# A change to a kernel

A Trainium2 kernel in Tile for eight cores. Each change is traced through the code before it is run; then its result is given, and at the end why.

## The inputs

From the reference program:

~~~python
D_MODEL = 1024
BATCH = 1
SEQ = 256
DEPTH = 1
DEC_BATCH = 1
DEC_SEQ = 1024
PAST_LEN = 128
N_ATT_HEADS = 16
N_KV_GROUPS = 4
ATT_HEAD_DIM = D_MODEL // N_ATT_HEADS
ATT_WIDTH = N_ATT_HEADS * ATT_HEAD_DIM
KV_WIDTH = N_KV_GROUPS * ATT_HEAD_DIM
WINDOW = 128
BLOCK = 128
N_MLSTM_HEADS = 4
MLSTM_WIDTH = D_MODEL
MLSTM_HEAD_DIM = MLSTM_WIDTH // N_MLSTM_HEADS
CHUNK = 128
FORGET_BIAS = 3.0
D_FF = 2816
CONV_WIDTH = 3
EPS = 1e-6
SPLIT_SIZES = (ATT_WIDTH, KV_WIDTH, KV_WIDTH,
               MLSTM_WIDTH, MLSTM_WIDTH, MLSTM_WIDTH, MLSTM_WIDTH,
               2 * N_MLSTM_HEADS, 2 * N_MLSTM_HEADS, 2 * D_MODEL)
IN_WIDTH = int(sum(SPLIT_SIZES))
SPLIT_POINTS = tuple(int(c) for c in np.cumsum(SPLIT_SIZES)[:-1])
kernel_name = "hybrid_bidir_mlstm_swa_encoder"
F32 = jnp.float32
_drawn_inputs = setup_float32
def setup_float32(seed: int = 0) -> dict:
    key = jax.random.key(0)
    ks = jax.random.split(key, 20)
    nrm = lambda k, shape, s: jax.random.normal(k, shape, F32) * s
    gain = lambda k, n: 1.0 + nrm(k, (DEPTH, n), 0.05)
    return {
        "x_prompt": nrm(ks[0], (BATCH, SEQ, D_MODEL), 1.0),
        "x_sample": nrm(ks[1], (DEC_BATCH, DEC_SEQ, D_MODEL), 1.0),
        "pre_mix_norm": gain(ks[2], D_MODEL),
        "w_in": nrm(ks[3], (DEPTH, D_MODEL, IN_WIDTH), D_MODEL ** -0.5),
        "b_in": nrm(ks[4], (DEPTH, IN_WIDTH), 0.02),
        "attn_sink": nrm(ks[5], (DEPTH, N_ATT_HEADS), 0.5),
        "mlstm_norm": gain(ks[6], MLSTM_WIDTH),
        "w_att_branch": nrm(ks[7], (DEPTH, ATT_WIDTH, D_MODEL), ATT_WIDTH ** -0.5),
        "w_mlstm_branch": nrm(ks[8], (DEPTH, MLSTM_WIDTH, D_MODEL), MLSTM_WIDTH ** -0.5),
        "w_out": nrm(ks[9], (DEPTH, D_MODEL, D_MODEL), D_MODEL ** -0.5),
        "post_mix_norm": gain(ks[10], D_MODEL),
        "pre_ffn_norm": gain(ks[11], D_MODEL),
        "w_ffn_up": nrm(ks[12], (DEPTH, D_MODEL, 2 * D_FF), D_MODEL ** -0.5),
        "ffn_conv_w": nrm(ks[13], (DEPTH, CONV_WIDTH, D_FF), CONV_WIDTH ** -0.5),
        "ffn_conv_b": nrm(ks[14], (DEPTH, D_FF), 0.02),
        "w_ffn_down": nrm(ks[15], (DEPTH, D_FF, D_MODEL), D_FF ** -0.5),
        "post_ffn_norm": gain(ks[16], D_MODEL),
    }
def setup_float32(seed=0):
    import zlib
    import numpy as np
    out = dict(_drawn_inputs(seed))
    spreads = {}
    factors = {'attn_sink': 7.523, 'ffn_conv_b': 4.97}
    for name, (base, spread) in spreads.items():
        noise = np.random.default_rng([zlib.crc32(name.encode()), seed]).standard_normal(out[name].shape)
        drawn = base * np.exp(spread * noise) if base else spread * noise
        out[name] = __import__('jax').numpy.asarray(drawn.astype(out[name].dtype))
    for name, factor in factors.items():
        out[name] = (out[name] * factor).astype(out[name].dtype)
    return out
def setup_inputs():
    return {k: jnp.asarray(v).astype(jnp.bfloat16) for k, v in setup_float32(0).items()}
~~~

## The kernel

This version passes the check below. Parts that the changes do not touch are left out, as marked.

~~~python
import numpy as np
import ml_dtypes
import concourse.bass as bass
from concourse import mybir
from concourse.replica_groups import get_cc_xor_peer_info, get_hbm_peer
BF = mybir.dt.bfloat16
F32 = mybir.dt.float32
ACTF = mybir.ActivationFunctionType
ALU = mybir.AluOpType
AX = mybir.AxisListType
EPS = 1e-6
BIG = 1e30
D, FF = 1024, 2816
O_AQ, O_AK, O_AV, O_MQ, O_MK, O_MV, O_MO, O_IF, O_G = 0, 1024, 1280, 1536, 2560, 3584, 4608, 5632, 5648
def input_shard_spec():
    return {}
def _consts():
    p = np.arange(128)
    eye = np.eye(128)
    ij = np.concatenate([eye, eye[:, ::-1]], axis=1).astype(ml_dtypes.bfloat16)
    dist = np.full((128, 4, 128), BIG)
    q, k = p[:, None], p[None, :]
    dist[:, 0] = np.where(k >= q, 128 + q - k, BIG)
    dist[:, 1] = np.abs(q - k)
    dist[:, 2] = np.where(q >= k, 128 + k - q, BIG)
    dist[:, 3] = np.where(q + k >= 127, 255 - q - k, BIG)
    s, t = p[:, None], p[None, :]
    cb = np.zeros((128, 1024))
    cb[:, 0:512] = dist.reshape(128, 512)
    cb[:, 512:640] = s <= t
    cb[:, 640:768] = s >= t
    cb[:, 768:896] = np.where(s > t, BIG, 0)
    cb[:, 896:1024] = np.where(s < t, BIG, 0)
    oh = np.zeros((5, 5, 128))
    for c in range(5):
        oh[c, c] = 1.0
    tab = np.zeros((8, 8))
    slopes = 2.0 ** (-8.0 * np.arange(1, 17) / 16)
    for r in range(8):
        tab[r, 0:4] = slopes[(r // 2) * 4:(r // 2) * 4 + 4]
        tab[r, 4] = r > 0
        tab[r, 5] = r == 7
    bf = ml_dtypes.bfloat16
    return ij, cb.astype(bf), oh.reshape(5, 640).astype(bf), tab.astype(np.float32)
def kernel(tc, ins, outs):
    from contextlib import ExitStack
    nc = tc.nc
    G8 = [list(range(8))]
    pid = nc.partition_id()
    a = pid % 2
    b = pid // 2
    W = {k: ins[k] for k in ins}
    xp, xs = W["x_prompt"][0], W["x_sample"][0]
    w_in, b_in = W["w_in"][0], W["b_in"][0]
    ij_np, cb_np, oh_np, tab_np = _consts()
    ij_d = nc.inline_tensor(ij_np, name="ij_c")
    cb_d = nc.inline_tensor(cb_np, name="cb_c")
    oh_d = nc.inline_tensor(oh_np, name="oh_c")
    tab_d = nc.inline_tensor(tab_np, name="tab_c")
    with ExitStack() as es:
        pool = es.enter_context(tc.sbuf_pool(name="pool", bufs=1))
        wk = es.enter_context(tc.sbuf_pool(name="wk", bufs=2))
        ring1 = es.enter_context(tc.sbuf_pool(name="ring1", bufs=5))
        esP, esA, esM = ExitStack(), ExitStack(), ExitStack()
        ps = esP.enter_context(tc.psum_pool(name="ps", bufs=1))
        pa = esA.enter_context(tc.sbuf_pool(name="pa", bufs=1, reuse_waits="tile"))
        def T(shape, dt=BF, name=None):
            return pool.tile(shape, dt, name=name)
        def TA(shape, dt=BF, name=None):
            return pa.tile(shape, dt, name=name)
        def pmm():
            return ps.tile([128, 512], F32, name="mm", tag="mm", bufs=2)
        def psc():
            return ps.tile([128, 512], F32, name="sc", tag="sc", bufs=2)
        def ptr():
            return ps.tile([128, 1024], BF, name="tr", tag="tr", bufs=2)
        def pacc():
            return ps.tile([128, 512], F32, name="acc", tag="acc", bufs=2)
        def mm(out, pairs):
            n = len(pairs)
            for i, (l, r) in enumerate(pairs):
                nc.tensor.matmul(out, lhsT=l, rhs=r, start=(i == 0), stop=(i == n - 1))
        def wch(ring=None):
            return (ring or ring1).tile([128, 8, 1024], BF, name="wch", tag="wch")
        r_att = TA([128, 384], BF, "r_att")
        r_k = TA([128, 1280], BF, "r_k")
        r_v = TA([128, 5 * 257], BF, "r_v")
        r_g = T([128, 16], F32, "r_g")
        yrA = T([128, 8, 168], BF, "yrA")
        yrM = T([128, 8, 168], BF, "yrM")
        def wslice(off, mul, n):
            return w_in[:, bass.ds(off + b * mul, n)].rearrange("(k p) c -> p k c", p=128)
        def kp(ap):
            return ap.rearrange("(k p) c -> p k c", p=128)
        wX, wA, wB = wch(), wch(), wch()
        xt = [wX[:, i, :] for i in range(5)]
        wbc = TA([128, 1024], BF, "wbc")
        perm = T([128, 128], BF, "perm")
        epsc = T([128, 1], F32, "epsc")
        nc.vector.memset(epsc[:], EPS)
        onesb = T([128, 128], BF, "onesb")
        nc.vector.memset(onesb[:], 1.0)
        warm0 = T([128, 1], F32, "warm0")
        zer = TA([128, 512], BF, "zer")
        nc.gpsimd.memset(zer[:], 0.0)
        nc.sync.dma_start(out=xt[0], in_=xp[bass.ds(a * 128, 128), :])
        nc.scalar.dma_start(out=wbc[:], in_=W["pre_mix_norm"][0:1, :].to_broadcast([128, 1024]))
        nc.scalar.activation(warm0[:], epsc[:], ACTF.Sqrt)
        nc.sync.dma_start(out=perm[:], in_=ij_d[:, bass.ds(a * 128, 128)])
        nc.sync.dma_start(out=xt[1], in_=xs[bass.ds(a * 7 * 128, 128), :])
        nc.sync.dma_start(out=wA[:, :, 0:256], in_=wslice(O_MV, 256, 256))
        bbc = TA([128, 592], BF, "bbc")
        for off, mul, n, c0 in ((O_MV, 256, 256, 0), (O_AV, 64, 64, 256), (O_MO, 256, 256, 336)):
            nc.gpsimd.dma_start(out=bbc[:, c0:c0 + n], in_=b_in[bass.ds(off + b * mul, n)].unsqueeze(0).to_broadcast([128, n]))
        nc.gpsimd.dma_start(out=bbc[:, 320:336], in_=b_in[O_IF:O_IF + 16].unsqueeze(0).to_broadcast([128, 16]))
        for i in range(1, 4):
            nc.sync.dma_start(out=xt[1 + i], in_=xs[bass.ds((a * (7 - 2 * i) + i) * 128, 128), :])
        ij = T([128, 256], BF, "ij")
        nc.sync.dma_start(out=ij[:], in_=ij_d[:])
        nc.sync.dma_start(out=wA[:, :, 256:320], in_=wslice(O_AV, 64, 64))
        nc.sync.dma_start(out=wA[:, :, 320:336], in_=kp(w_in[:, O_IF:O_IF + 16]))
        nc.sync.dma_start(out=wA[:, :, 336:400], in_=wslice(O_AK, 64, 64))
        nc.sync.dma_start(out=wA[:, :, 464:720], in_=wslice(O_AQ, 256, 256))
        prow = T([9, 128], BF, "prow")
        for off, r0 in ((O_AQ, 0), (O_MQ, 2), (O_MK, 4)):
            nc.sync.dma_start(out=prow[r0:r0 + 2, :], in_=b_in[bass.ds(off + b * 256, 256)].rearrange("(j p) -> j p", p=128))
        nc.sync.dma_start(out=prow[6:7, 0:64], in_=b_in[bass.ds(O_AK + b * 64, 64)].unsqueeze(0))
        nc.sync.dma_start(out=prow[6:7, 64:128], in_=b_in[bass.ds(O_AK + b * 64, 64)].unsqueeze(0))
        nc.sync.dma_start(out=prow[7:9, :], in_=W["mlstm_norm"][0, bass.ds(b * 256, 256)].rearrange("(j p) -> j p", p=128))
        nc.sync.dma_start(out=wB[:, :, 0:256], in_=wslice(O_MK, 256, 256))
        cb = TA([128, 1024], BF, "cb")
        nc.sync.dma_start(out=cb[:], in_=cb_d[:])
        tab = T([128, 8], F32, "tab")
        nc.sync.dma_start(out=tab[:], in_=tab_d[bass.ds(pid, 1), :].to_broadcast([128, 8]))
        sink16 = T([128, 4], BF, "sink16")
        nc.sync.dma_start(out=sink16[:], in_=W["attn_sink"][0:1, bass.ds(b * 4, 4)].to_broadcast([128, 4]))
        nc.sync.dma_start(out=wB[:, :, 256:512], in_=wslice(O_MQ, 256, 256))
        nc.sync.dma_start(out=wA[:, :, 720:976], in_=wslice(O_MO, 256, 256))
        ohb = TA([5, 640], BF, "ohb")
        nc.sync.dma_start(out=ohb[:], in_=oh_d[:])
        xo = [wX[:, 5 + h, :] for h in range(2)]
        S = pid
        S7 = 7 - S
        nc.sync.dma_start(out=xo[0][0:1, :], in_=xp[bass.ds((S * 16 + 255) % 256, 1), :])
        nc.sync.dma_start(out=xo[0][1:18, :], in_=xp[bass.ds(S * 16, 17), :])
        nc.sync.dma_start(out=xo[0][18:19, :], in_=xs[bass.ds((S * 64 + 1023) % 1024, 1), :])
        nc.sync.dma_start(out=xo[0][19:84, :], in_=xs[bass.ds(S * 64, 65), :])
        nc.sync.dma_start(out=xo[1][0:65, :], in_=xs[bass.ds(S7 * 64 + 511, 65), :])
        nc.sync.dma_start(out=xo[1][65:66, :], in_=xs[bass.ds((S7 * 64 + 576) % 1024, 1), :])
        nc.sync.dma_start(out=xo[1][66:83, :], in_=xp[bass.ds(S7 * 16 + 127, 17), :])
        nc.sync.dma_start(out=xo[1][83:84, :], in_=xp[bass.ds((S7 * 16 + 144) % 256, 1), :])
        pst = wX[:, 7, 0:128]
        r0 = 0
        for ap, n in ((b_in[O_G:O_G + 2048], 16), (W["post_mix_norm"][0], 8), (W["pre_ffn_norm"][0], 8), (W["post_ffn_norm"][0], 8),
                      (W["ffn_conv_w"][0].rearrange("t c -> (t c)"), 66), (W["ffn_conv_b"][0], 22)):
            nc.sync.dma_start(out=pst[r0:r0 + n, :], in_=ap.rearrange("(j p) -> j p", p=128))
            r0 += n
        oneb8 = T([128, 128], BF, "oneb8")
        nc.gpsimd.memset(oneb8[:], 1.0 / 128)
        I_f32 = T([128, 128], F32, "I_f32")
        half_c = T([128, 1], F32, "half_c")
        nc.vector.memset(half_c[:], -0.5)
        ones_f = TA([128, 128], F32, "ones_f")
        nc.gpsimd.memset(ones_f[:], 1.0)
        ysA = TA([128, 8, 168], BF, "ysA")
        ysM = TA([128, 8, 168], BF, "ysM")
        nc.gpsimd.memset(ysA[:], 0.0)
        nc.gpsimd.memset(ysM[:], 0.0)
        I_b = ij[:, 0:128]
        J_b = ij[:, 128:256]
        dist = cb[:, 0:512]
        mskU, mskD = cb[:, 768:896], cb[:, 896:1024]
        mL, m7 = tab[:, 4:5], tab[:, 5:6]
        hT = TA([128, 8, 640], BF, "hT")
        ss = T([128, 8], F32, "ss")
        v = TA([128, 5, 257], BF, "v")
        av = TA([128, 5, 64], BF, "av")
        gall = T([128, 5, 16], F32, "gall")
        nc.vector.memset(v[:, :, 256:257], 1.0)
        def rms_rows(x, np_, col, out, act_sqrt=True):
            junk = wk.tile([128, 1024], BF, name="junk", tag="junk", bufs=1)
            nc.scalar.activation(junk[0:np_, :], x, ACTF.Square, accum_out=ss[0:np_, col:col + 1])
            st = wk.tile([128, 2], F32, name="st", tag="st")
            if act_sqrt:
                nc.scalar.activation(st[0:np_, 0:1], ss[0:np_, col:col + 1], ACTF.Sqrt, scale=1.0 / D, bias=epsc[0:np_, :])
                nc.vector.reciprocal(st[0:np_, 1:2], st[0:np_, 0:1])
            else:
                nc.gpsimd.tensor_scalar(st[0:np_, 0:1], ss[0:np_, col:col + 1], 1.0 / D, EPS, op0=ALU.mult, op1=ALU.add)
                nc.gpsimd.tensor_tensor(st[0:np_, 1:2], st[0:np_, 0:1], half_c[0:np_, :], op=ALU.pow)
            nc.vector.scalar_tensor_tensor(out, x, st[0:np_, 1:2], wbc[0:np_, :], op0=ALU.mult, op1=ALU.mult)
        def warm_pe(n, c=512):
            pd = pmm()
            for _ in range(n):
                nc.tensor.matmul(pd[:, 0:c], lhsT=zer[:, 0:128], rhs=zer[:, 0:c], start=True, stop=True)
        hs, sts = {}, {}
        def t_sq(i):
            x = xt[i]
            st = sts[i] = wk.tile([128, 4], F32, name="st", tag="st")
            junk = wk.tile([128, 1024], BF, name="junk", tag="junk", bufs=1)
            if i == 0:
                nc.scalar.activation(junk[:, 0:512], x[:, 0:512], ACTF.Square, accum_out=st[:, 2:3])
                nc.vector.tensor_tensor_reduce(out=junk[:, 512:1024], in0=x[:, 512:1024], in1=x[:, 512:1024], scale=1.0, scalar=0.0,
                                               op0=ALU.mult, op1=ALU.add, accum_out=st[:, 3:4])
                nc.vector.tensor_tensor(ss[:, 0:1], st[:, 2:3], st[:, 3:4], op=ALU.add)
            else:
                nc.scalar.activation(junk[:], x, ACTF.Square, accum_out=ss[:, i:i + 1])
            nc.scalar.activation(st[:, 0:1], ss[:, i:i + 1], ACTF.Sqrt, scale=1.0 / D, bias=epsc[:])
        def t_xw(i, eng):
            hs[i] = wk.tile([128, 1024], BF, name="h", tag="h")
            eng.tensor_tensor(hs[i][:], xt[i], wbc[:], op=ALU.mult)
        def t_h(i):
            st, h = sts[i], hs[i]
            nc.vector.reciprocal(st[:, 1:2], st[:, 0:1])
            pts = []
            for z in range(2):
                zs = slice(z * 512, z * 512 + 512)
                nc.vector.tensor_scalar(h[:, zs], h[:, zs], st[:, 1:2], None, op0=ALU.mult)
                pt = ptr()
                for k in range(4 * z, 4 * z + 4):
                    nc.tensor.transpose(pt[:, (k % 4) * 128:(k % 4 + 1) * 128], h[:, k * 128:(k + 1) * 128], perm[:])
                pts.append(pt[:, 0:512].rearrange("p (k t) -> p k t", k=4))
            hs[i] = pts
        def t_ev(i):
            nc.scalar.copy(hT[:, 0:4, i * 128:(i + 1) * 128], hs[i][0])
            nc.vector.tensor_copy(hT[:, 4:8, i * 128:(i + 1) * 128], hs[i][1])
        pgv = {}
        def t_mv(i):
            pg = pgv[i] = pmm()
            mm(pg[:, 0:256], [(hT[:, k, i * 128:(i + 1) * 128], wA[:, k, 0:256]) for k in range(8)])
        def t_mve(i):
            nc.vector.tensor_tensor(v[:, i, 0:256], pgv[i][:, 0:256], bbc[:, 0:256], op=ALU.add)
        def t_ai(i):
            pg = pgv[10 + i] = psc()
            mm(pg[:, 0:80], [(hT[:, k, i * 128:(i + 1) * 128], wA[:, k, 256:336]) for k in range(8)])
        def t_aie(i):
            pg = pgv[10 + i]
            nc.vector.tensor_tensor(av[:, i, :], pg[:, 0:64], bbc[:, 256:320], op=ALU.add)
            nc.vector.tensor_tensor(gall[:, i, :], pg[:, 64:80], bbc[:, 320:336], op=ALU.add)
        def proj1(dst, w, c, scale, bc, c0, dve=False):
            pg = pmm()
            mm(pg[:, 0:320], [(w[:, k, c:c + 128], hT[:, k, c0:c0 + 320]) for k in range(8)])
            if dve:
                nc.vector.tensor_scalar(dst[:, c0:c0 + 320], pg[:, 0:320], scale, bcol[:, bc:bc + 1], op0=ALU.mult, op1=ALU.add)
            else:
                nc.scalar.activation(dst[:, c0:c0 + 320], pg[:, 0:320], ACTF.Identity, bias=bcol[:, bc:bc + 1], scale=scale)
        kT = TA([128, 2, 640], BF, "kT")
        akT = TA([128, 640], BF, "akT")
        aqT = TA([128, 2, 640], BF, "aqT")
        mqT = TA([128, 2, 640], BF, "mqT")
        og = TA([128, 5, 256], BF, "og")
        bcol = T([128, 9], F32, "bcol")
        mnorm = bcol[:, 7:9]
        def per_core_cols():
            pt = ptr()
            nc.tensor.transpose(pt[:, 0:9], prow[0:9, :], I_b[0:9, 0:9])
            nc.vector.tensor_scalar(bcol[:, 0:2], pt[:, 0:2], -0.125, None, op0=ALU.mult)
            nc.vector.tensor_copy(bcol[:, 2:4], pt[:, 2:4])
            nc.vector.tensor_scalar(bcol[:, 4:6], pt[:, 4:6], 0.0625, None, op0=ALU.mult)
            nc.vector.tensor_copy(bcol[:, 6:7], pt[:, 6:7])
            nc.vector.tensor_scalar(bcol[:, 7:9], pt[:, 7:9], 16.0, None, op0=ALU.mult)
            nc.gpsimd.tensor_copy(wA[:, :, 400:464], wA[:, :, 336:400])
        def p_ak(c0):
            proj1(akT[:], wA, 336, 1.0, 6, c0, c0 > 0)
        def p_aq(j, c0):
            proj1(aqT[:, j, :], wA, 464 + 128 * j, -0.125, j, c0, c0 > 0)
        gsel = T([128, 4, 5], F32, "gsel")
        fx = T([128, 4, 10], F32, "fx")
        lf = T([128, 10], F32, "lf")
        Bc = T([128, 10], F32, "Bc")
        tot = T([128, 10], F32, "tot")
        pre = T([128, 10], F32, "pre")
        u = T([128, 10], F32, "u")
        ur = T([128, 256], F32, "ur")
        scn = T([128, 256], BF, "scn")
        scd = T([128, 128], BF, "scd")
        dg = T([128, 10], F32, "dg")
        bm = T([128, 20], F32, "bm")
        cu = T([128, 10], F32, "cu")
        sg = T([128, 16], F32, "sg")
        def g0():
            for c, e in enumerate((a * 4 + b, (1 - a) * 4 + b, a * 4 + b + 8, (1 - a) * 4 + b + 8)):
                nc.vector.tensor_copy(gsel[:, c, :].unsqueeze(2), gall[:, :, bass.ds(e, 1)])
            nc.vector.tensor_scalar(fx[:, 0, :], gsel[:, 2:4, :].rearrange("p c i -> p (c i)"), 3.0, None, op0=ALU.add)
            nc.scalar.activation(fx[:, 1, :], fx[:, 0, :], ACTF.Abs)
            nc.scalar.activation(fx[:, 2, :], fx[:, 1, :], ACTF.Exp, scale=-1.0)
            nc.scalar.activation(fx[:, 3, :], fx[:, 2, :], ACTF.Ln, bias=1.0)
            nc.vector.scalar_tensor_tensor(lf[:], fx[:, 0, :], 0.0, fx[:, 3, :], op0=ALU.min, op1=ALU.subtract)
            nc.scalar.activation(fx[:, 2, 0:1], fx[:, 3, 0:1], ACTF.Exp)
        E_ = mybir.EngineType
        with tc.manual_schedule(engines={E_.PE, E_.DVE, E_.Activation}):
            warm_pe(8)
            t_sq(0)
            t_xw(0, nc.vector)
            t_sq(1)
            t_h(0)
            t_xw(1, nc.vector)
            t_ev(0)
            t_sq(2)
            t_mv(0)
            t_h(1)
            t_xw(2, nc.vector)
            t_ev(1)
            t_mve(0)
            t_sq(3)
            t_mv(1)
            t_xw(3, nc.gpsimd)
            t_h(2)
            t_ev(2)
            t_mve(1)
            t_sq(4)
            t_mv(2)
            t_ai(0)
            t_ai(1)
            t_xw(4, nc.gpsimd)
            t_h(3)
            t_aie(0)
            t_aie(1)
            t_ev(3)
            t_mve(2)
            per_core_cols()
            p_ak(0)
            t_mv(3)
            t_ai(2)
            t_h(4)
            t_ev(4)
            t_mve(3)
            t_aie(2)
        p_aq(0, 0)
        t_mv(4)
        t_mve(4)
        p_aq(1, 0)
        for i in (3, 4):
            t_ai(i)
            t_aie(i)
        g0()
        p_ak(320)
        nsink = T([128, 4], F32, "nsink")
        nc.gpsimd.tensor_scalar(nsink[:], sink16[:], -1.0, None, op0=ALU.mult)
        Dh = TA([128, 4, 512], F32, "Dh")
        for r in range(4):
            nc.gpsimd.tensor_scalar(Dh[:, r, :], dist, tab[:, r:r + 1], None, op0=ALU.mult)
        cf = TA([128, 384], F32, "cf")
        nc.gpsimd.tensor_copy(cf[:, 0:256], cb[:, 512:768])
        nc.gpsimd.tensor_copy(cf[:, 256:384], ij[:, 128:256])
        nc.gpsimd.tensor_copy(I_f32[:], ij[:, 0:128])
        triU, triD, J_f = cf[:, 0:128], cf[:, 128:256], cf[:, 256:384]
        I_f = I_f32[:]
        s_att = TA([128, 384], BF, "s_att")
        nc.gpsimd.tensor_copy(s_att[:, 0:128], akT[:, 0:128])
        nc.gpsimd.tensor_copy(s_att[:, 128:256], akT[:, 512:640])
        nc.gpsimd.tensor_copy(s_att[:, 256:320], av[:, 0, :])
        nc.gpsimd.tensor_copy(s_att[:, 320:384], av[:, 4, :])
        oR = [None, None]
        esC = ExitStack()
        cc = esC.enter_context(tc.collective(
            replica_groups=G8,
            shared_outs=[r_att[:], r_k[:], r_v[:], r_g[:], yrA[:], yrM[:]],
            sems=6))
        def pair_send(sem, sends):
            for arm in tc.SwitchCoreId([mybir.EngineType.Pool], n=128):
                pr = get_hbm_peer(arm.pa)
                to = dict(pid=pr.peer_pid, routing_id=pr.peer_routing_id, dma_engine_mask=pr.peer_dma_mask)
                for dst, src in sends:
                    cc.remote_dma(dst, src, remote_sem=cc.sems[sem], **to)
            cc.wait_inc(cc.sems[sem], 16 * len(sends), acquire=[d for d, _ in sends])
        p_aq(0, 320)
        p_aq(1, 320)
        def chunk(src3, ring=None):
            t = wch(ring)
            nc.sync.dma_start(out=t[:], in_=src3)
            return t
        wg = [chunk(kp(w_in[:, O_G + 1024 * j:O_G + 1024 * (j + 1)])) for j in range(2)]
        gt = T([128, 16, 168], BF, "gt")
        xTo = T([128, 8, 168], BF, "xTo")
        hTo = T([128, 8, 168], BF, "hTo")
        pcol = T([128, 128], F32, "pcol")
        bgh = T([128, 16], F32, "bgh")
        mA = T([128, 8, 168], BF, "mA")
        def f_mo(i):
            pg = pmm()
            mm(pg[:, 0:256], [(hT[:, k, i * 128:(i + 1) * 128], wA[:, k, 720:976]) for k in range(8)] + [(oneb8[:], bbc[:, 336:592])])
            th = wk.tile([128, 256], F32, name="oth", tag="oth")
            nc.scalar.activation(th[:], pg[:, 0:256], ACTF.Tanh, scale=0.5)
            nc.gpsimd.tensor_scalar(og[:, i, :], th[:], 0.5, 0.5, op0=ALU.mult, op1=ALU.add)
        def f_own(h):
            idm = I_b[0:84, 0:84] if h == 0 else J_b[0:84, 44:128]
            hh = wk.tile([128, 1024], BF, name="hh", tag="h")
            rms_rows(xo[h][0:84, :], 84, 5 + h, hh[0:84, :], act_sqrt=False)
            for src, dst in ((xo[h], xTo), (hh, hTo)):
                pt = ptr()
                for k in range(8):
                    nc.tensor.transpose(pt[:, k * 84:(k + 1) * 84], src[0:84, k * 128:(k + 1) * 128], idm)
                nc.vector.tensor_copy(dst[:, :, h * 84:(h + 1) * 84], pt[:, 0:672].rearrange("p (k t) -> p k t", k=8))
            for c in (h * 84, h * 84 + 18):
                nc.gpsimd.tensor_scalar(xTo[:, :, c:c + 1], xTo[:, :, c:c + 1], mL, None, op0=ALU.mult)
        def f_pst():
            pt = ptr()
            nc.tensor.transpose(pt[:, 0:128], pst, I_b)
            nc.vector.tensor_copy(pcol[:], pt[:, 0:128])
            nc.gpsimd.tensor_scalar(bgh[:], pcol[:, 0:16], 0.5, None, op0=ALU.mult)
        def f_gate(m):
            pg = pmm()
            w = wg[m // 8]
            mm(pg[:, 0:168], [(w[:, k, (m % 8) * 128:(m % 8 + 1) * 128], hTo[:, k, :]) for k in range(8)])
            th = wk.tile([128, 168], BF, name="gth", tag="gth")
            nc.scalar.activation(th[:], pg[:, 0:168], ACTF.Tanh, scale=0.5, bias=bgh[:, m:m + 1])
            nc.gpsimd.tensor_scalar(gt[:, m, :], th[:], 0.5, 0.5, op0=ALU.mult, op1=ALU.add)
        def ymov(yr, kt, h0, h1):
            bb, j = kt // 2, kt % 2
            return yr[:, 2 * bb + h0:2 * bb + h1, j * 84:(j + 1) * 84]
        def f_wa(m):
            pg = pmm()
            mm(pg[:, 0:168].rearrange("p (a c) -> p a c", a=2), [(wts['wa'][:, k, m * 128:(m + 1) * 128], ymov(yrA, k, 0, 2)) for k in range(8)])
            nc.vector.tensor_tensor(mA[:, m, :], pg[:, 0:168], gt[:, m, :], op=ALU.mult)
        def g1():
            pg = pacc()
            nc.tensor.matmul(pg[:, 0:5], lhsT=triU, rhs=lf[:, 0:5], start=True, stop=True)
            nc.tensor.matmul(pg[:, 5:10], lhsT=triD, rhs=lf[:, 5:10], start=True, stop=True)
            nc.tensor.matmul(pg[:, 16:26], lhsT=ones_f[:], rhs=lf[:], start=True, stop=True)
            nc.vector.tensor_copy(tot[:], pg[:, 16:26])
            nc.vector.memset(pre[:], 0.0)
            for i in (2, 3, 4):
                nc.gpsimd.tensor_tensor(pre[:, i:i + 1], pre[:, i - 1:i], tot[:, i - 1:i], op=ALU.add)
            for i in (3, 2, 1):
                nc.vector.tensor_tensor(pre[:, 5 + i:6 + i], pre[:, 6 + i:7 + i], tot[:, 6 + i:7 + i], op=ALU.add)
            nc.vector.tensor_tensor(Bc[:], pg[:, 0:10], pre[:], op=ALU.add)
            nc.vector.tensor_tensor(u[:], gsel[:, 0:2, :].rearrange("p c i -> p (c i)"), Bc[:], op=ALU.subtract)
        def g2():
            pu = pacc()
            nc.tensor.transpose(pu[0:5, 0:128], u[:, 0:5], I_f)
            nc.tensor.transpose(pu[0:5, 128:256], u[:, 5:10], J_f)
            nc.vector.tensor_copy(ur[0:5, :], pu[0:5, 0:256])
            for d in range(2):
                nc.vector.tensor_tensor_scan(scn[0:5, d * 128:(d + 1) * 128], ur[0:5, d * 128:(d + 1) * 128], ur[0:5, d * 128:(d + 1) * 128],
                                             -BIG, op0=ALU.max, op1=ALU.max)
                nc.vector.tensor_scalar(dg[0:5, d * 5:d * 5 + 5], I_f[0:5, 0:5], scn[0:5, d * 128 + 127:d * 128 + 128], None, op0=ALU.mult)
            nc.vector.tensor_copy(scd[0:5, ::-1], scn[0:5, 128:256])
        def g3():
            pb = pacc()
            nc.tensor.matmul(pb[:, 0:10], lhsT=ones_f[0:5, :], rhs=dg[0:5, :], start=True, stop=True)
            nc.tensor.matmul(pb[:, 10:15], lhsT=scn[0:5, 0:128], rhs=I_b[0:5, 0:5], start=True, stop=True)
            nc.tensor.matmul(pb[:, 15:20], lhsT=scd[0:5, :], rhs=I_b[0:5, 0:5], start=True, stop=True)
            nc.vector.tensor_copy(bm[:], pb[:, 0:20])
            nc.vector.memset(cu[:], 0.0)
            nc.vector.memset(sg[:], 0.0)
            for i in (2, 3, 4):
                nc.vector.tensor_tensor(cu[:, i:i + 1], cu[:, i - 1:i], bm[:, i - 1:i], op=ALU.max)
            nc.gpsimd.tensor_copy(sg[:, 0:5], u[:, 0:5])
            nc.gpsimd.tensor_copy(sg[:, 5:6], tot[:, 0:1])
            nc.gpsimd.tensor_tensor(sg[:, 6:7], pre[:, 4:5], tot[:, 4:5], op=ALU.add)
            nc.vector.tensor_tensor(sg[:, 7:8], cu[:, 0:1], bm[:, 0:1], op=ALU.max)
            nc.vector.tensor_tensor(sg[:, 8:9], cu[:, 4:5], bm[:, 4:5], op=ALU.max)
        def f_kx():
            pair_send(1, [(r_k[:], kT[:].rearrange("p j t -> p (j t)")), (r_v[:], v[:].rearrange("p i e -> p (i e)"))])
        def f_gx():
            pair_send(2, [(r_g[:], sg[:])])
        pair_send(0, [(r_att[:], s_att[:])])
        fillers = []
        F = fillers.append
        def fk(j, c0):
            return lambda: proj1(kT[:, j, :], wB, 128 * j, 0.0625, 4 + j, c0, j == 0)
        def fq(j, c0):
            return lambda: proj1(mqT[:, j, :], wB, 256 + 128 * j, 1.0, 2 + j, c0)
        F(fk(0, 0)); F(g1); F(fk(0, 320)); F(fk(1, 0)); F(g2); F(fk(1, 320)); F(f_kx)
        F(fq(0, 0)); F(g3); F(f_gx); F(fq(0, 320)); F(fq(1, 0)); F(fq(1, 320))
        F(f_pst)
        F(lambda: f_own(0))
        F(lambda: f_own(1))
        wts = {}
        F(lambda: wts.update(wa=chunk(kp(W["w_att_branch"][0]))))
        for i in range(5):
            F(lambda i=i: f_mo(i))
        F(lambda: wts.update(wm=chunk(kp(W["w_mlstm_branch"][0])), wo=chunk(kp(W["w_out"][0]))))
        for m in range(16):
            F(lambda m=m: f_gate(m))
        def fill(n):
            for _ in range(n):
                if fillers:
                    fillers.pop(0)()
        pm = esM.enter_context(tc.sbuf_pool(name="pm", bufs=2, reuse_waits="tile"))
        def pm1(shape, dt=BF, name=None):
            return pm.tile(shape, dt, name=name, bufs=1)
        def kb(i0, i1):
            return akT[:, i0 * 128:i1 * 128]
        def avs(i0, i1):
            return [av[:, i, :] for i in range(i0, i1)]
        def segs_of(i):
            if i == 0:
                return [(kb(0, 1), avs(0, 1), 1, 2), (r_att[:, 0:128], [r_att[:, 256:320]], 3, 4)]
            if i == 1:
                return [(kb(1, 3), avs(1, 3), 1, 3)]
            if i < 4:
                return [(kb(i - 1, i + 2), avs(i - 1, i + 2), 0, 3)]
            return [(kb(3, 5), avs(3, 5), 0, 2), (r_att[:, 128:256], [r_att[:, 320:384]], 3, 4)]
        def to_send(ys, yo, i, scale):
            pt = ptr()
            for j in range(2):
                nc.tensor.transpose(pt[:, j * 128:(j + 1) * 128], yo[:, j * 128:(j + 1) * 128], I_b)
            to_send_evac(ys, pt, i, scale)
        def to_send_evac(ys, pt, i, scale, split=False):
            if split:
                s0 = 2 * (i - 1)
                dst = ys[:, s0:s0 + 2, :].rearrange("p s (j c) -> p j s c", j=2)[:, :, :, 19:83]
                src = pt[:, 0:256].rearrange("p (j s t) -> p j s t", j=2, s=2)
                nc.vector.tensor_tensor(dst, src, scale.unsqueeze(2).unsqueeze(3).to_broadcast([128, 2, 2, 64]), op=ALU.mult)
            for j in range(0 if split else 2):
                if i == 0:
                    dst = ys[:, :, j * 84 + 1:j * 84 + 17]
                    src = pt[:, j * 128:(j + 1) * 128].rearrange("p (s t) -> p s t", s=8)
                else:
                    s0 = 2 * (i - 1)
                    dst = ys[:, s0:s0 + 2, j * 84 + 19:j * 84 + 83]
                    src = pt[:, j * 128:(j + 1) * 128].rearrange("p (s t) -> p s t", s=2)
                if scale is None:
                    nc.vector.tensor_copy(dst, src)
                else:
                    nc.scalar.activation(dst, src, ACTF.Copy, scale=scale[:, j:j + 1])
            y4 = ys[:].rearrange("p s (j c) -> p s j c", j=2)
            if i == 0:
                nc.gpsimd.tensor_copy(y4[:, 1:8, :, 0:1], y4[:, 0:7, :, 16:17])
                nc.gpsimd.tensor_copy(y4[:, 0:7, :, 17:18], y4[:, 1:8, :, 1:2])
            else:
                s0 = 2 * (i - 1)
                e = min(s0 + 2, 7)
                eng = nc.vector if split else nc.gpsimd
                eng.tensor_copy(y4[:, s0 + 1:e + 1, :, 18:19], y4[:, s0:e, :, 82:83])
                f0 = max(s0 - 1, 0)
                eng.tensor_copy(y4[:, f0:s0 + 1, :, 83:84], y4[:, f0 + 1:s0 + 2, :, 19:20])
        blk = {}
        def at_s(p):
            i, rp = order[p // 2], p % 2
            if rp == 0:
                blk[i] = dict(nm=pm.tile([128, 4], F32, name="anm", tag="anm", bufs=3), sm=pm.tile([128, 16], F32, name="asm", tag="asm", bufs=3))
            B = blk[i]
            B[rp] = pm.tile([128, 2, 384], BF, name="P", tag="P", bufs=3)
            for rr in range(2):
                r = 2 * rp + rr
                p0 = 64 * rr
                pS = psc()
                sS = pm.tile([128, 384], F32, name="sS", tag="sS", bufs=3)
# ... lines 541 to 558 left out
        def at_t(p):
            i, rp = order[p // 2], p % 2
            B = blk[i]
            nb = sum(len(x[1]) for x in segs_of(i))
            pT = ptr()
            for rr in range(2):
                for j in range(nb):
                    nc.tensor.transpose(pT[:, (rr * nb + j) * 128:(rr * nb + j + 1) * 128], B[rp][:, rr, j * 128:(j + 1) * 128], I_b)
            PT = pm.tile([128, 768], BF, name="PT", tag="PT", bufs=3)
            nc.vector.tensor_copy(PT[:, 0:2 * nb * 128], pT[:, 0:2 * nb * 128])
            B[rp] = PT
        def at_v(p):
            i, rp = order[p // 2], p % 2
            B = blk[i]
# ... lines 573 to 579 left out
            if rp == 1:
# ... lines 581 to 583 left out
                yo = pm.tile([128, 256], BF, name="yo", tag="yo")
# ... lines 585 to 588 left out
        def at_step(p):
            if p < 10:
                at_s(p)
            yield
            if 0 <= p - 1 < 10:
                at_t(p - 1)
            yield
            if 0 <= p - 2 < 10:
                at_v(p - 2)
            if p >= 4 and p % 2 == 0:
                i = order[(p - 4) // 2]
                to_send(ysA, blk[i]["yo"], i, None)
        for p in range(6):
            for _ in at_step(p):
# ... lines 603 to 641 left out
        def scores(ksrc, n0, n1):
            pS = psc()
            mm(pS[:, 0:n1 - n0], [(ksrc(j), mqT[:, j, n0:n1]) for j in range(2)])
            return pS
# ... lines 646 to 650 left out
        def expw():
            return pm.tile([128, 512], BF, name="ew", tag="ew", bufs=3)
# ... lines 653 to 667 left out
        def peer_tile(jb):
            n0, n1 = (0, 128) if jb == 0 else (128, 640)
            pS = scores(lambda j: rk[:, j, jb * 128:(jb + 1) * 128], n0, n1)
            e = expw()
            nc.scalar.activation(e[:, 0:n1 - n0], Gb[:, 1, n0:n1], ACTF.Exp, scale=-1.0, bias=r_g[:, jb:jb + 1])
            nc.vector.tensor_tensor(Apt[:, jb, 0:n1 - n0], pS[:, 0:n1 - n0], e[:, 0:n1 - n0], op=ALU.mult)
# ... lines 674 to 690 left out
        def fin_d(i, mid=None):
            B = fs[i]
            st = B["st"] = pm.tile([128, 8], F32, name="mst", tag="mst", bufs=5)
            dp = ((0, B["pU"]), (1, B["pD"]))
            for d, p_ in dp:
                nc.vector.scalar_tensor_tensor(st[:, 6 + d:7 + d], p_[:, 256:257], -1.0, flo[:, d * 5 + i:d * 5 + i + 1], op0=ALU.mult, op1=ALU.max)
            if mid:
                mid()
            for d, p_ in dp:
                nc.vector.tensor_tensor(st[:, d:d + 1], p_[:, 256:257], st[:, 6 + d:7 + d], op=ALU.max)
        def fin_r(i):
            B = fs[i]
            st = B["st"]
            nc.vector.reciprocal(st[:, 2:4], st[:, 0:2])
            t1 = B["t1"] = pm.tile([128, 256], F32, name="mt1", tag="mt1", bufs=3)
            nc.scalar.activation(t1[:], B["pU"][:, 0:256], ACTF.Copy, scale=st[:, 2:3])
        def fin_s(i):
            B = fs[i]
            st, t1 = B["st"], B["t1"]
            hb = B["hb"] = pm.tile([128, 256], BF, name="mhb", tag="mhb", bufs=4)
# ... lines 711 to 719 left out
        def fin_y(i):
            B = fs[i]
            yo = B["yo"] = pm.tile([128, 256], BF, name="yom", tag="yom", bufs=2)
            nc.vector.tensor_scalar(yo[:], B["hb"][:], B["st"][:, 6:7], None, op0=ALU.mult)
        def fin_c(i, split=False):
            pt = ptr()
            for j in range(2):
                nc.tensor.transpose(pt[:, j * 128:(j + 1) * 128], fs[i]["yo"][:, j * 128:(j + 1) * 128], I_b)
            to_send_evac(ysM, pt, i, mnorm, split)
        def wa_mm(m, pg):
            o = pg[:, (m % 3) * 168:(m % 3 + 1) * 168].rearrange("p (a c) -> p a c", a=2)
            mm(o, [(wts['wa'][:, k, m * 128:(m + 1) * 128], ymov(yrA, k, 0, 2)) for k in range(8)])
        def wa_ev(m0, pg, n):
            nc.vector.tensor_tensor(mA[:, m0:m0 + n, :], pg[:, 0:n * 168].rearrange("p (m c) -> p m c", m=n), gt[:, m0:m0 + n, :], op=ALU.mult)
        def fix(yr, halves=(0, 1)):
            y5 = yr[:].rearrange("p (b a) (j c) -> p b a j c", a=2, j=2)
            for a0 in halves:
                for d, s in ((17, 16), (83, 82)):
                    dst = y5[:, :, a0, :, d:d + 1].squeeze(3)
                    src = y5[:, :, 1 - a0, :, s:s + 1].squeeze(3)
                    nc.vector.scalar_tensor_tensor(dst, src, m7, dst, op0=ALU.mult, op1=ALU.add)
# ... lines 741 to 748 left out
        for p in range(6, 14):
            for z, _ in enumerate(at_step(p)):
                if z < 2:
                    fill(1)
                if mt:
                    mt.pop(0)()
        incA = cc.remote_dma_broadcast_einops(yrA[:], ysA[:], remote_sem=cc.sems[3], rearrange="R p S f -> S p R f")
        cc.wait_inc(cc.sems[3], incA, acquire=[yrA[:]])
        while mt:
# ... lines 758 to 764 left out
        def up_chunk(c, ring):
            n = 512 if c < 5 else 256
            t = wch(ring)
            if c:
                gate_src = yrA if c == 1 else yrM
                nc.gpsimd.tensor_copy(t[0:1, 0, 0:1], gate_src[0:1, 0, 0:1])
                nc.gpsimd.tensor_copy(t[0:1, 0, 512:513], gate_src[0:1, 0, 0:1])
            nc.sync.dma_start(out=t[:, :, 0:n], in_=kp(up_w[:, c * 512:c * 512 + n]))
            nc.sync.dma_start(out=t[:, :, 512:512 + n], in_=kp(up_w[:, FF + c * 512:FF + c * 512 + n]))
            wu[c] = t
        up_chunk(0, ring1)
        with tc.manual_schedule(engines={E_.PE, E_.DVE, E_.Activation, E_.Pool, E_.SP}):
# ... lines 777 to 813 left out
            wa_mm(7, wa2)
            incM = cc.remote_dma_broadcast_einops(yrM[:], ysM[:], remote_sem=cc.sems[4], rearrange="R p S f -> S p R f")
            cc.wait_inc(cc.sems[4], incM, acquire=[yrM[:]])
            wa_ev(0, wa0, 3)
# ... lines 818 to 823 left out
        ps = es.enter_context(tc.psum_pool(name="psb", bufs=1))
# ... lines 825 to 827 left out
        def TB(shape, dt=BF, name=None):
            return pbp.tile(shape, dt, name=name)
        def pb_():
            return ps.tile([128, 512], F32, name="b", tag="b", bufs=6)
        def pacc2():
            return ps.tile([128, 512], F32, name="ac2", tag="ac2", bufs=2)
# ... lines 834 to 837 left out
        def dn_chunk(c, ring):
            n = 8 if c < 2 else 6
            t = wch(ring)
            nc.sync.dma_start(out=t[:, 0:n, :], in_=kp(W["w_ffn_down"][0, c * 1024:c * 1024 + n * 128, :]))
            wd[c] = t
# ... lines 843 to 852 left out
        def bc(col, n, w):
            return col.unsqueeze(2).to_broadcast([128, n, w])
        def merge(h, q):
            c0 = h * 84
            pg = pb_()
            p3 = pg[:, 0:336].rearrange("p (m t) -> p m t", m=4)
            for m4 in range(4):
                m = q * 4 + m4
                mm(p3[:, m4, :], [(wts['wm'][:, k, m * 128:(m + 1) * 128], ymov(yrM, k, h, h + 1).squeeze(1)) for k in range(8)])
            t = wkb.tile([128, 4, 84], F32, name="mgt", tag="mgt")
            nc.vector.tensor_tensor(t[:], p3, gt[:, 8 + q * 4:12 + q * 4, c0:c0 + 84], op=ALU.mult)
            nc.vector.tensor_tensor(mg[:, q * 4:q * 4 + 4, c0:c0 + 84], t[:], mA[:, q * 4:q * 4 + 4, c0:c0 + 84], op=ALU.add)
        def warm(func):
            d = wkb.tile([1, 1], F32, name="warm", tag="warm")
            nc.scalar.activation(d[:], epsc[0:1, :], func)
        def rstd_bc(sq, n, out=None):
            pn = pacc2()
            mm(pn[:, 0:n], [(onesb[:], sq[:, m, 0:n]) for m in range(8)])
            s_ = wkb.tile([128, 84], F32, name="rs", tag="rs")
            nc.scalar.activation(s_[:, 0:n], pn[:, 0:n], ACTF.Sqrt, scale=1.0 / D, bias=epsc[:])
            r_ = out if out is not None else wkb.tile([128, 84], F32, name="rr", tag="rr")[:, 0:n]
            nc.vector.reciprocal(r_, s_[:, 0:n])
            return r_
        def wo_mm(h, q):
            pg = pb_()
            for m4 in range(4):
                m = q * 4 + m4
                mm(pg[:, m4 * 84:(m4 + 1) * 84], [(wts['wo'][:, k, m * 128:(m + 1) * 128], mg[:, k, h * 84:h * 84 + 84]) for k in range(8)])
            return pg
        class MixNorm:
            def __init__(self, h):
                self.h = h
                self.sq = wkb.tile([128, 8, 84], BF, name="sqa", tag="sq")
                self.ow = wkb.tile([128, 8, 84], F32, name="ow", tag="ow")
            def evac(self, q, pg):
                sl = slice(q * 4, q * 4 + 4)
                p3 = pg[:, 0:336].rearrange("p (m t) -> p m t", m=4)
                nc.scalar.activation(self.sq[:, sl, :], p3, ACTF.Square)
                nc.vector.tensor_tensor(self.ow[:, sl, :], p3, bc(wpm[:, sl], 4, 84), op=ALU.mult)
            def first(self):
                h, ow = self.h, self.ow
                c0 = h * 84
                rs = rstd_bc(self.sq, 84)
                self.sq2 = wkb.tile([128, 8, 84], BF, name="sqb", tag="sq")
                for q in range(2):
                    sl = slice(q * 4, q * 4 + 4)
                    nc.vector.tensor_tensor(ow[:, sl, :], ow[:, sl, :], rs[:, 0:84].unsqueeze(1).to_broadcast([128, 4, 84]), op=ALU.mult)
                    nc.vector.tensor_tensor(x1[:, sl, c0:c0 + 84], ow[:, sl, :], xTo[:, sl, c0:c0 + 84], op=ALU.add)
                    nc.vector.tensor_tensor(xw[:, sl, c0:c0 + 84], x1[:, sl, c0:c0 + 84], bc(wpf[:, sl], 4, 84), op=ALU.mult)
                    nc.scalar.activation(self.sq2[:, sl, :], x1[:, sl, c0:c0 + 84], ACTF.Square)
            def second(self):
                c0 = self.h * 84
                rstd_bc(self.sq2, 84, rs2[:, c0:c0 + 84])
                nc.gpsimd.tensor_tensor(h2[:, :, c0:c0 + 84], xw[:, :, c0:c0 + 84], rs2[:, c0:c0 + 84].unsqueeze(1).to_broadcast([128, 8, 84]), op=ALU.mult)
# ... lines 907 to 921 left out
        NU = 6
        def up_mm(i, pg, h0, h1):
            src = xw if i < NU else h2
            w = wu[i // 4]
            ca = (i % 4) * 128
            for z in range(2):
                mm(pg[:, z * 168 + h0 * 84:z * 168 + h1 * 84], [(w[:, k, z * 512 + ca:z * 512 + ca + 128], src[:, k, h0 * 84:h1 * 84]) for k in range(8)])
        def up_act(i, pg):
            asb = wkb.tile([128, 168], F32, name="asb", tag="asb")
# ... lines 931 to 934 left out
            def shifted(off0, off1):
                base = asb[:]
                return bass.AP(tensor=base.tensor, offset=base.offset + off0, ap=[base.ap[0], [84 + off1 - off0, 2], [1, 82]])
            cv = wkb.tile([128, 2, 82], F32, name="cv", tag="cv")
# ... lines 939 to 941 left out
            ge = wkb.tile([128, 2, 82], F32, name="ge", tag="ge")
# ... lines 943 to 948 left out
        def res_rows(h):
            if h == 0:
                src = x1[:, :, 1:83]
            else:
                xr = wkb.tile([128, 8, 84], F32, name="xr", tag="ow")
                nc.gpsimd.tensor_copy(xr[:, :, 81::-1], x1[:, :, 85:167])
                src = xr[:, :, 0:82]
            for q in range(2):
                pt = pb_()
                for m4 in range(4):
                    nc.tensor.transpose(pt[0:82, m4 * 128:(m4 + 1) * 128], src[:, q * 4 + m4, :], I_f32[:])
                nc.scalar.copy(x1T[h][:, q * 512:(q + 1) * 512], pt[0:82, :])
# ... lines 961 to 985 left out
        def down_alloc(nb):
            return [pb_() for _ in range(nb)]
        def dmm(po, h, m, k0, k1):
            per = 8 // len(po)
            for k in range(k0, k1):
                nc.tensor.matmul(po[m // per][:, (m % per) * 82:(m % per + 1) * 82], lhsT=wd[k // 8][:, k % 8, m * 128:(m + 1) * 128],
                                 rhs=f[:, k, h, :], start=(k == 0), stop=(k == 21))
        def fin_evac(h, po, q, sq, ow):
            per = 8 // len(po)
            sl = slice(q * per, q * per + per)
            p3 = po[q][:, 0:per * 82].rearrange("p (m t) -> p m t", m=per)
            dst = (lambda t_: t_[:, sl, 0:82]) if h == 0 else (lambda t_: t_[:, sl, 81::-1])
            nc.scalar.activation(dst(sq), p3, ACTF.Square)
            nc.vector.tensor_tensor(dst(ow), p3, bc(wpo[:, sl], per, 82), op=ALU.mult)
        def fin_tail(h, sq, ow):
# ... lines 1001 to 1007 left out
            st = wkb.tile([128, 2], F32, name="fst", tag="fst")
            nc.scalar.activation(st[0:82, 0:1], pn[0:82, 0:1], ACTF.Sqrt, scale=1.0 / D, bias=epsc[0:82, :])
            nc.vector.reciprocal(st[0:82, 1:2], st[0:82, 0:1])
            oA = wk.tile([128, 1024], BF, name="oA", tag="h")
# ... lines 1012 to 1026 left out
            def ov(ap, p):
                v_ = ap.rearrange("(s p) d -> p s d", p=p)
                return v_ if h == 0 else v_[:, ::-1, :]
# ... lines 1030 to 1035 left out
        sqf = [wkb.tile([128, 8, 84], BF, name="sqf", tag="sq") for _ in range(2)]
        owf = [wkb.tile([128, 8, 84], F32, name="owf", tag="ow") for _ in range(2)]
# ... lines 1038 to 1056 left out
~~~

## The check

Each version is built for the chip and then run in the instruction-level simulator with its race detector on. The run must end, and the outputs must be finite and agree with the reference within bounds. A version can fail by a data race, a semaphore race, a deadlock, NaN or inf, wrong values, a read of memory that it has not written, or a refusal by the build. The simulator fills memory that was never written with NaN and refuses most reads of bytes that still belong to an earlier tile. Tile gives a tile its slot at its first write; tiles of one tag take their slots in the order in which the code first writes them, while other ready work may be reordered; a deadlock over slots is found when the kernel is built.

## Change 1, to the kernel above

~~~diff
--- before.py
+++ after.py
@@ -164,8 +164,6 @@
         nc.gpsimd.memset(ones_f[:], 1.0)
         ysA = TA([128, 8, 168], BF, "ysA")
         ysM = TA([128, 8, 168], BF, "ysM")
-        nc.gpsimd.memset(ysA[:], 0.0)
-        nc.gpsimd.memset(ysM[:], 0.0)
         I_b = ij[:, 0:128]
         J_b = ij[:, 128:256]
         dist = cb[:, 0:512]
@@ -206,8 +204,11 @@
                 nc.scalar.activation(junk[:], x, ACTF.Square, accum_out=ss[:, i:i + 1])
             nc.scalar.activation(st[:, 0:1], ss[:, i:i + 1], ACTF.Sqrt, scale=1.0 / D, bias=epsc[:])
         def t_xw(i, eng):
-            hs[i] = wk.tile([128, 1024], BF, name="h", tag="h")
-            eng.tensor_tensor(hs[i][:], xt[i], wbc[:], op=ALU.mult)
+            if i in (2, 3):
+                hs[i] = (ysM, ysA)[i - 2][:].rearrange("p s c -> p (s c)")[:, 0:1024]
+            else:
+                hs[i] = wk.tile([128, 1024], BF, name="h", tag="h")[:]
+            eng.tensor_tensor(hs[i], xt[i], wbc[:], op=ALU.mult)
         def t_h(i):
             st, h = sts[i], hs[i]
             nc.vector.reciprocal(st[:, 1:2], st[:, 0:1])
@@ -292,37 +293,37 @@
             t_sq(0)
             t_xw(0, nc.vector)
             t_sq(1)
+            t_xw(2, nc.gpsimd)
             t_h(0)
             t_xw(1, nc.vector)
+            t_h(1)
             t_ev(0)
             t_sq(2)
             t_mv(0)
-            t_h(1)
-            t_xw(2, nc.vector)
             t_ev(1)
+            t_xw(3, nc.gpsimd)
+            t_h(2)
             t_mve(0)
             t_sq(3)
             t_mv(1)
-            t_xw(3, nc.gpsimd)
-            t_h(2)
             t_ev(2)
+            t_xw(4, nc.gpsimd)
+            t_h(3)
             t_mve(1)
             t_sq(4)
             t_mv(2)
             t_ai(0)
+            t_ev(3)
             t_ai(1)
-            t_xw(4, nc.gpsimd)
-            t_h(3)
+            t_h(4)
             t_aie(0)
+            t_mve(2)
             t_aie(1)
-            t_ev(3)
-            t_mve(2)
             per_core_cols()
             p_ak(0)
+            t_ev(4)
             t_mv(3)
             t_ai(2)
-            t_h(4)
-            t_ev(4)
             t_mve(3)
             t_aie(2)
         p_aq(0, 0)
@@ -334,6 +335,8 @@
             t_aie(i)
         g0()
         p_ak(320)
+        nc.gpsimd.memset(ysA[:], 0.0)
+        nc.gpsimd.memset(ysM[:], 0.0)
         nsink = T([128, 4], F32, "nsink")
         nc.gpsimd.tensor_scalar(nsink[:], sink16[:], -1.0, None, op0=ALU.mult)
         Dh = TA([128, 4, 512], F32, "Dh")
~~~

### Trace

1. The diff, hunk by hunk.
   - Hunk 1 removes the early Pool memsets of `ysA` and `ysM` (SBUF, pool `pa`).
   - Hunk 2 makes `t_xw` put products 2 and 3 into `ysM` and `ysA` viewed as [128,1344] and cut to 0:1024. Products 0, 1 and 4 keep tag `h` of `wk` (2 slots).
   - Hunk 3 reorders the calls inside `manual_schedule` for PE, DVE and Activation, touching tags `tr`, `mm`, `sc` (2 slots each), `st` and `h`. `t_xw(2)` moves to Pool.
   - Hunk 4 puts both memsets after `p_ak(320)`.

2. Are the bytes of `ysM`/`ysA` written before reading? `eng.tensor_tensor(hs[i], xt[i], wbc[:], ...)` writes all 1024 columns, and `t_h` reads only `h[:, zs]` for 0:512 and 512:1024. The sends come much later, after `nc.gpsimd.memset(ysA[:], 0.0)` has covered all 1344 columns. Those memsets overwrite bytes read by the transposes of `t_h`; the pair is a tracked write-after-read on named tiles, so Tile adds the wait. `to_send` writes after the memsets in code order, also tracked.

3. Operand legality. Pool reads `xt[2]` and `wbc`, both SBUF, and writes SBUF bf16. No PSUM is touched, as the Trainium skill requires of GpSimd. 8*168 = 1344 is at least 1024, so the slice stays inside the row.

4. Tag `h`: products 0 and 1 take the two slots and product 4 reuses slot 0. Its last readers are the transposes of `t_h(0)`, long before `t_xw(4)`. Tag `st`: `t_sq(2)` needs `sts[0]` back, last read in `t_h(0)`; `t_sq(3)` needs `sts[1]`, last read in `t_h(1)`; `t_sq(4)` needs `sts[2]`, last read in `t_h(2)`. Each call stands earlier.

5. Tags `mm` and `sc`. `mm` order: warm, mv0, mv1, mv2, `p_ak(0)`, mv3. mv2 takes mv0's slot after `t_mve(0)`, `p_ak(0)` takes mv1's after `t_mve(1)`, mv3 takes mv2's after `t_mve(2)`. `sc`: ai2 needs ai0's slot, read by `t_aie(0)`, which stands before. No cycle in either.

6. Tag `tr`, early trips. `t_h` calls `ptr()` twice, so one call fills both slots. `t_h(0)` fills them, and `t_h(1)` now stands before `t_ev(0)`. Does that stall forever? PE waits at the first transpose of `t_h(1)` for `t_ev(0)`. ACT's order is sq0, sq1, ev0; nothing there needs the stalled PE work. DVE's order is the scales of `t_h(0)`, xw1, the reciprocal and two scales of `t_h(1)`, then ev0's copy; the scales write SBUF in place and need no PSUM. Both copies run, so PE proceeds: a delay only.

7. Tag `tr`, middle trips: `t_ev(1)` precedes `t_h(2)`, `t_ev(2)` precedes `t_h(3)`, and `t_ev(3)` precedes `t_h(4)`. These are in order.

8. Tag `tr`, last trip. After `t_h(4)` both slots hold its tiles. The next calls are `t_aie(0)`, `t_mve(2)`, `t_aie(1)`, `per_core_cols()`, `p_ak(0)`, `t_ev(4)`. `per_core_cols` does `pt = ptr()` and writes it first with `nc.tensor.transpose(pt[:, 0:9], prow[0:9, :], I_b[0:9, 0:9])`. That is a third live tile. Who frees a slot?
   - The z=0 tile is freed by `nc.scalar.copy(hT[:, 0:4, ...], hs[i][0])` of `t_ev(4)` on ACT.
   - The z=1 tile is freed by `nc.vector.tensor_copy(hT[:, 4:8, ...], hs[i][1])` on DVE.

9. Can either run? On ACT, `p_ak(0)` stands before `t_ev(4)`; `proj1` with `dve = c0 > 0` false issues `nc.scalar.activation(..., bias=bcol[:, bc:bc + 1])`. It needs the `p_ak(0)` matmuls, behind the blocked transpose on PE, and `bcol` column 6, copied from the blocked `pt`. On DVE, `nc.vector.tensor_scalar(bcol[:, 0:2], pt[:, 0:2], ...)` stands before ev4's copy and also needs that `pt`. All three engines are in the manual set, so their order is the written one and the copies cannot move ahead. In the old order `t_ev(3)` stood before `per_core_cols()` and `t_h(4)` after it, so slots were free there.

10. The cycle closes: PE transpose waits for slot, slot waits for ACT or DVE copy, and each copy waits behind work that needs the PE transpose. It holds on every schedule that keeps the listed order. No earlier hunk shows a race, unwritten read or illegal operand. The forecast is a deadlock over the two `tr` slots at `per_core_cols`, found when the kernel is built.

Verdict before the run: it deadlocks (chance of passing: 5 in 100).

### Result

The version deadlocked.

~~~text
concourse.bass_interp.DeadlockException: Deadlock detected!
Tile tr_387 (needed by I-388, InstMatmult from kernel.py::256) is waiting for a slot of tag 'tr' (without tag= or offset=, a tile's tag is its name) of pool 'ps' (bufs=2); all of that tag's slots are held by tr_371, tr_377.
Tile wch_1512 (needed by I-1513, InstDMACopy from kernel.py::373) is waiting for a slot of tag 'wch' (without tag= or offset=, a tile's tag is its name) of pool 'ring1' (bufs=5); all of that tag's slots are held by wch_122, wch_123, wch_124, wch_542, wch_544.
If the tiles on a line above must be live at the same time, raise bufs= for their tag or give some of them another tag.
Core 0, ins I-389, InstTensorScalarPtr from kernel.py::257 deadlocked waiting for instruction I-388, InstMatmult from kernel.py::256 to complete in instruction I-389
Core 0, ins I-390, InstTensorCopy from kernel.py::258 deadlocked waiting for instruction I-388, InstMatmult from kernel.py::256 to complete in instruction I-390
Core 0, ins I-390, InstTensorCopy from kernel.py::258 deadlocked waiting for instruction I-389, InstTensorScalarPtr from kernel.py::257 to start in instruction I-390
Core 0, ins I-391, InstTensorScalarPtr from kernel.py::259 deadlocked waiting for instruction I-388, InstMatmult from kernel.py::256 to complete in instruction I-391
Core 0, ins I-391, InstTensorScalarPtr from kernel.py::259 deadlocked waiting for instruction I-390, InstTensorCopy from kernel.py::258 to start in instruction I-391
Core 0, ins I-391, InstTensorScalarPtr from kernel.py::259 deadlocked waiting for instruction I-389, InstTensorScalarPtr from kernel.py::257 to start in instruction I-391
Core 0, ins I-392, InstTensorCopy from kernel.py::260 deadlocked waiting for instruction I-388, InstMatmult from kernel.py::256 to complete in instruction I-392
Core 0, ins I-392, InstTensorCopy from kernel.py::260 deadlocked waiting for instruction I-390, InstTensorCopy from kernel.py::258 to start in instruction I-392
[cut]
~~~

## Trying a fix

Steps 8 to 10 found this fault: tr_387, first written by I-388, is the pt of per_core_cols(), and tr_371 and tr_377 are the two tiles of t_h(4). A repair must put t_ev(4) before per_core_cols(), which keeps the early t_h(4).

~~~diff
--- before.py
+++ after.py
@@ -320,7 +320,7 @@
             t_mve(2)
             t_aie(1)
+            t_ev(4)
             per_core_cols()
             p_ak(0)
-            t_ev(4)
             t_mv(3)
             t_ai(2)
~~~

The copies of t_ev(4) now need only the transposes of t_h(4), which stand earlier on PE, so both tr slots come free before per_core_cols() asks for one. The mm and sc orders do not change. The wch_1512 line should vanish, since its tile is likely held up behind the same cycle. The remaining risk is a fault that the deadlock hid, such as the moved memsets or the ysM and ysA views; none shows in the printed code. Chance of passing: 90 in 100.

The patched version passed the check.

The run confirms that freeing both `tr` slots before `per_core_cols()` removes the deadlock; the patched version was not run on a chip. The patch cures the fault. It gives up placing `p_ak(0)` ahead of the copies of `t_ev(4)`. The cause's "must put t_ev(4) before per_core_cols()" is too strong: by the code, `per_core_cols()` between `t_ev(3)` and `t_h(4)` would also close no cycle.

## Why change 1 failed

Under `manual_schedule` each listed engine keeps its written order, and a new tile needs a free slot or one whose last use, read or write, can run. When every slot of the tag is held, at least one must be freed by an instruction that does not stand behind work that needs the new tile, directly or through another engine. Here the copies that free the two slots both stood behind such work. The original order protected these lines: `t_ev(3)` stood before `per_core_cols()` and `t_h(4)` after it, so both `tr` slots could come free in time.

On a chip. The build stops while the instructions are being ordered, so no program exists and nothing reaches a chip.

The trace in hindsight. Steps 8, 9 and 10 decided the case, and they hold. Step 6 judged `t_h(1)` before `t_ev(0)` a delay only, and the patched version keeps that order and passes. It also keeps the reuse of `ysM` and `ysA` from step 2. The trace did not mention the `wch` line. That line is gone with the cycle, with no `wch` line of the code changed.

To carry over. When calls are reordered inside a `manual_schedule` block, count the live tiles of each tag at every new allocation. Where all slots are held, check on each engine's written order that at least one slot is freed by instructions that do not stand behind one that needs the new tile, directly or through another engine.
